# A change to a kernel

A Trainium2 kernel in raw Bass. Each change is traced through the code before it is run; then its result is given, and at the end why.

## The inputs

From the reference program:

~~~python
D_MODEL = 1024
BATCH = 1
SEQ = 256
DEPTH = 2
GRID_W = 64
CTX_LEN = 256
MIX_WIDTH = D_MODEL
RWKV_WIDTH = MIX_WIDTH // 2
CONV_WIDTH = MIX_WIDTH - RWKV_WIDTH
HEAD_SIZE = 64
RWKV_HEADS = RWKV_WIDTH // HEAD_SIZE
DECAY_LORA = 64
ICLR_LORA = 64
GATE_LORA = 128
CONV_K = 3
D_FF = 7 * D_MODEL // 2
N_EXPERTS = 8
TOP_K = 2
N_DENSE = (DEPTH + 1) // 2
N_MOE = DEPTH // 2
DN_ALPHA = (2 * DEPTH) ** 0.25
DN_BETA = (8 * DEPTH) ** -0.25
LN_EPS = 1e-5
GN_EPS = 64e-5
NORM_EPS = 1e-12
PROJ_SIZES = (RWKV_WIDTH, RWKV_WIDTH, RWKV_WIDTH, 2 * DECAY_LORA, 2 * ICLR_LORA, GATE_LORA, CONV_WIDTH, CONV_WIDTH, CONV_WIDTH)
PROJ_COLS = sum(PROJ_SIZES)
SPLIT_IDX = tuple(sum(PROJ_SIZES[:i + 1]) for i in range(len(PROJ_SIZES) - 1))
VALUE_GROUPS = (2, 8)
kernel_name = "hybrid_rwkv7_shortconv_moe_deepnorm_dit"
~~~

The reference program's inputs, by name, type and shape:

~~~text
x: float32 [1, 256, 1024]
c: float32 [1, 1024]
ctx: float32 [1, 256, 1024]
c_ctx: float32 [1024]
w_mod: float32 [2, 1024, 6144]
b_mod: float32 [2, 6144]
w_in: float32 [2, 1024, 3456]
rk_w0: float32 [2, 2, 512]
rk_w2: float32 [2, 2, 64, 512]
rk_a0: float32 [2, 2, 512]
rk_a2: float32 [2, 2, 64, 512]
rk_kk: float32 [2, 512]
rk_ka: float32 [2, 512]
rk_rk: float32 [2, 8, 64]
rk_g2: float32 [2, 128, 512]
rk_lnx_g: float32 [2, 512]
rk_lnx_b: float32 [2, 512]
conv_w: float32 [2, 3, 512]
w_out: float32 [2, 1024, 1024]
ln1_g: float32 [2, 1024]
ln1_b: float32 [2, 1024]
ln2_g: float32 [2, 1024]
ln2_b: float32 [2, 1024]
ffn_w1: float32 [1, 1024, 3584]
ffn_w3: float32 [1, 1024, 3584]
ffn_w2: float32 [1, 3584, 1024]
router_w: float32 [1, 1024, 8]
router_b: float32 [1, 8]
moe_w1: float32 [1, 8, 1024, 3584]
moe_w3: float32 [1, 8, 1024, 3584]
moe_w2: float32 [1, 8, 3584, 1024]
~~~

## The kernel

This version passes the check below. Parts that the changes do not touch are left out, as marked.

~~~python
import concourse.bass as bass
from concourse import mybir
from contextlib import ExitStack
def hybrid_kernel(nc, x, c, ctx, c_ctx, w_mod, b_mod, w_in, rk_w0, rk_w2, rk_a0, rk_a2, rk_kk, rk_ka, rk_rk, rk_g2,
                  rk_lnx_g, rk_lnx_b, conv_w, w_out, ln1_g, ln1_b, ln2_g, ln2_b, ffn_w1, ffn_w3, ffn_w2,
                  router_w, router_b, moe_w1, moe_w3, moe_w2, out):
    fp32 = mybir.dt.float32
    i32 = mybir.dt.int32
    f32r = mybir.dt.float32r
    ALU = mybir.AluOpType
    ACT = mybir.ActivationFunctionType
    AX = mybir.AxisListType
    P = 128
    L = w_mod.shape[0]
    D = x.shape[2]
    KD = D // P
    TC, TL = ctx.shape[1], x.shape[1]
    T = TC + TL
    W = rk_kk.shape[1]
    NP = W // P
    HS = 64
    NH = W // HS
# ... lines 23 to 25 left out
    NE = moe_w1.shape[1]
    DECAY = 0.6065306597126334
    ALPHA = float((2 * L) ** 0.25)
    LN_EPS, GN_EPS = 1e-5, 64e-5
# ... lines 30 to 37 left out
    with es:
        def sb(name, shape, dt=fp32):
            return es.enter_context(nc.sbuf_tensor(name, shape, dt))
        sems = {}
        def sem(name):
            if name not in sems:
                sems[name] = es.enter_context(nc.semaphore(name))
            return sems[name]
        def wait(eng, name, value):
            if isinstance(value, int) and value <= 0:
                return
            eng.wait_ge(sem(name), value)
        x_store = nc.dram_tensor("x_store", [P, KD, T], fp32).ap()
        n_slots = (NE + TL * 2 // SLOTS) * SLOTS
# ... lines 52 to 57 stand in the diff
        above = sb("above", [P, P])
        ident_c = sb("ident_c", [P, HS])
        level_c = sb("level_c", [P, 2, 6, HS])
        par = sb("par", [P, L, P])
        ccol = sb("ccol", [P, 2 * KD])
        csig = sb("csig", [P, 2 * KD])
        cs = sb("cs", [P, 2 * KD + 30])
        mc = sb("mc", [P, L, 2, 6 * KD])
        one_ka = sb("one_ka", [P, L, NP])
        qm = sb("qm", [P, 2 * NP * NT])
        qt = sb("qt", [P, 2 * NP * NT])
        e1 = sb("e1", [P, 2, NP, NT])
        e2 = sb("e2", [P, 2, NP, NT])
        fac = sb("fac", [P, 2, NP, 4])
        COLS = {}
        at = 0
        for nm, n in (("b_mod", 6 * KD), ("w0", 2 * NP), ("a0", 2 * NP), ("kk", NP), ("ka", NP), ("rk", NP),
                      ("lnxg", NP), ("lnxb", NP), ("conv", 3 * NP), ("ln1g", KD), ("ln1b", KD), ("ln2g", KD),
# ... lines 76 to 79 left out
        def pcol(l, nm, i=0):
            return par[:, l, COLS[nm] + i:COLS[nm] + i + 1]
# ... lines 82 to 87 left out
        arena = sb("arena", [P, SIZE])
# ... lines 89 to 92 left out
        def area(off, *dims):
            n = 1
            for d in dims:
                n *= d
            assert off + n <= SIZE, (off, n)
            v = arena[:, off:off + n]
            if len(dims) == 1:
                return v
            names = "abcdef"[:len(dims)]
            return v.rearrange(f"p ({' '.join(names)}) -> p {' '.join(names)}", **dict(zip(names, dims)))
        same = area(o_rest + 8192, 8, P)
        level = area(o_rest + 8192 + 8 * P, 6, P)
        tri = area(o_rest + 8192 + 14 * P, 4, P)
        X = area(o_x, KD, T)
# ... lines 107 to 109 left out
        MIX = area(o_mix, KD, T)
        xrows = area(o_mix, NT, D)
        w2z = area(o_mix, 2, 2, W)
        g2 = area(o_mix, W)
# ... lines 114 to 116 left out
        VTK = area(o_hb, NT, NP, P)
        RATE1 = area(o_hb + 2048, NP, T)
        V = area(o + 4096, NP, T)
# ... lines 120 to 123 left out
        Y = area(o + 16384, NP, T)
        CC = area(o + 18432, NP, T)
        U = area(o + 20480, NP, T)
        GD = area(o + 22528, T)
# ... lines 128 to 135 left out
        MC = area(o_stage + 3584, NP, HS)
        AR = [area(o + 23040, NP, 2, P), area(o + 24064, NP, 2, P), area(o_stage + 2560, NP, 2, P)]
        mt = area(o_mix + 1536, NP, HS)
        wk = []
        for q in range(2):
            b = o_ring + q * 6144
            wk.append({
                "S1": [area(b, 4, HS), area(b + 256, 4, HS)], "S2": [area(b + 512, 4, 2, HS), area(b + 1024, 4, 2, HS)],
                "BK": [area(b + 1536, 4, P), area(b + 2048, 4, P)], "LC": area(b + 2560, 4, HS),
                "LM": area(b + 2816, 6, 4, HS), "T": [area(b + 4352, 4, HS), area(b + 4608, 4, HS)],
                "XT": area(b + 4864, 2, 2 * P), "TF": area(b + 5376, 2, P), "ZI": area(b + 5632, 2, P),
# ... lines 147 to 153 stand in the diff
        RTB = area(o + 12288, NP, T)
        RSQ = area(o + 14336, NP, T)
        RRS = area(o + 2048, NP, T)
        FS = area(o + 16384, 2, T)
        FP = area(o + 17408, 2, T)
        FACC = area(o + 18432, KD, T)
        HT = area(o_ln, 2, T)
# ... lines 161 to 166 left out
        ps = es.enter_context(nc.psum_tensor("bank", [P, 8, 512], fp32))
        bank = [ps[:, i, :] for i in range(8)]
# ... lines 169 to 269 left out
        def halves(d):
            return (slice(0, HS), slice(HS, P)) if d == 0 else (slice(HS, P), slice(0, HS))
        def half(i):
            return slice(HS * i, HS * i + HS)
        def blk(i):
            return slice(32 * i, 32 * i + 32)
# ... lines 276 to 288 left out
                    un += st_ % 4 != 3 or i_ < 2
                    updates[l_, st_, i_] = un
        UTOT = [updates[l_, 7, 3] for l_ in range(L)]
        def CTOK(l, ct):
            both = l < L - 1 or NP <= ct < 3 * NP + 2
# ... lines 294 to 299 stand in the diff
        NC = len(CHUNKS)
        rw = sb("rw", [P, KD, NE])
        rb = sb("rb", [P, NE])
        o_m = o_ring + 14 * UNIT
        table_at = [o_m + 5888]
# ... lines 305 to 338 left out
        assert o_ring + MRING * MUNIT <= o_m and table_at[0] <= o_ln, (table_at, o_ln)
# ... lines 340 to 356 left out
        def spans(b, s):
            n = CHUNKS[s][1]
            if n == 1024:
                return [(ps[:, b:b + 2, :].rearrange("p b n -> p (b n)")[:, 0:768], slice(0, 768))]
            return [(bank[b][:, 0:n // 2], slice(0, n // 2)), (bank[b + 1][:, 0:n // 4], slice(n // 2, n // 2 + n // 4))]
        def turned(b, s):
            n = CHUNKS[s][1] // 512 * 3
            return ps[:, b:b + 2, :].rearrange("p b (f n) -> p (b f) n", n=P)[:, 0:n], n
# ... lines 365 to 398 left out
        def results(eng, i, wide, narrow):
# ... lines 400 to 403 left out
            for q in narrow:
                eng.dma_start(y[NS_A:SLOTS, 256 * q:256 * q + 256], YS[blk(q), 512:768]).then_inc(sem("m_yo"), 16)
# ... lines 406 to 418 left out
        def moe_act(act, ln_act):
# ... lines 420 to 435 left out
            def item(i, more):
# ... lines 437 to 451 left out
                act.activation(YS, ps[:, 6:8, :].rearrange("p b n -> p (b n)")[:, 0:768], ACT.Copy).then_inc(sem("m_ys"), 1)
# ... lines 453 to 472 left out
        def moe_dve(dve, ln_dve, modulate, link):
# ... lines 474 to 491 left out
            tt(chosen, one_hot[:, 0], one_hot[:, 1], ALU.add).then_inc(sem("chosen"), 1)
# ... lines 493 to 495 left out
            ps = pk(3, 3, NE)
# ... lines 497 to 548 left out
            for m in range(KD):
                dve.wait_ge(sem("m_sc"), m // 2 + 1)
                stt(out=X[:, m, TC:T], in0=pk(m // 2, 2, TL)[:, m % 2], scalar=mc[:, 1, 1, 5 * KD + m:5 * KD + m + 1],
                    in1=X[:, m, TC:T], op0=ALU.mult, op1=ALU.add).then_inc(sem("z"), 1)
            ln_dve(3, slice(TC, T))
        def moe_pe(pe, ln_pe):
            mm = nc.tensor.matmul
# ... lines 556 to 570 left out
            ps = pk(3, 3, NE)
# ... lines 572 to 575 left out
            mm(ps[:, 2], ones_t, chosen[:, 1], start=False, stop=True).then_inc(sem("rank_mm"), 1)
# ... lines 577 to 661 left out
            ln_pe(3, slice(TC, T))
            for t in range(2):
                for h in range(2):
                    n = 2 * t + h
                    for k in range(4):
                        if t == 0:
                            pe.wait_ge(sem("ln_x"), 3 * KD + 4 * h + k + 1)
                        ins = nc.tensor.transpose(bank[n][:, k * P:(k + 1) * P], X[:, 4 * h + k, TC + P * t:TC + P * (t + 1)],
# ... lines 670 to 689 left out
        def _(pool):
            pc = [0]
            def link(ins):
                pc[0] += 1
                ins.then_inc(sem("pool_chain"), 1)
                pool.wait_ge(sem("pool_chain"), pc[0])
            def blocks(b):
                n, w = P >> b, 1 << b
                v = same[:, b, :].rearrange("p (n w) -> p n w", w=w)
                link(nc.gpsimd.memset(same[:, b, :], 1.0))
# ... lines 700 to 704 left out
            link(nc.gpsimd.tensor_copy(keep[:, 0], same[:, 0, :]))
            nc.gpsimd.memset(cs[:], 0.0).then_inc(sem("consts"), 1)
            link(nc.gpsimd.memset(mean_w[:], 1.0 / D))
            link(nc.gpsimd.memset(same[:, 7, :], 1.0))
            for b in range(1, 7):
                blocks(b)
            for b in range(6):
                link(nc.gpsimd.tensor_tensor(level[:, b, :], same[:, b + 1, :], same[:, b, :], ALU.subtract))
            for i in range(2):
                link(nc.gpsimd.tensor_copy(ident_c[half(i), :], keep[half(i), 0, half(i)]))
            for i, b in ((1, 6), (2, 7)):
                link(nc.gpsimd.tensor_copy(keep[:, i], same[:, b, :]))
            for i, (base, cm, st) in enumerate(((-1, -1, 1), (-1, 1, -1), (0, -1, 1), (0, 1, -1))):
                v = tri[:, i, :]
                link(nc.gpsimd.memset(v, 1.0))
                ins = nc.gpsimd.affine_select(out=v, in_=v, compare_op=ALU.is_ge, fill=0.0, base=base,
# ... lines 721 to 726 stand in the diff
                for i in range(2):
                    link(nc.gpsimd.tensor_tensor(level_c[half(i), d], level[half(i), :, half(i)],
                                                 tri[half(i), d:d + 1, half(i)].to_broadcast([HS, 6, HS]), ALU.mult))
            pool.sem_inc(sem("consts"), 1)
            for l in range(L):
# ... lines 732 to 736 left out
                nc.gpsimd.tensor_tensor(Qflat, Qflat, qm[:].unsqueeze(2).to_broadcast([P, 2 * NP * NT, P + 1]),
# ... lines 738 to 743 left out
                for st in range(8):
                    d, cn = st // 4, 8 * l + st
                    for k in range(6):
                        for q in range(2):
                            w, n = wk[q], 2 * cn + q + 1
                            if k == 0:
                                pool.wait_ge(sem("act_lc"), n)
                                wait(pool, "dve_t0", n - 2)
                                nc.gpsimd.tensor_tensor(w["LM"][:, 0], w["LC"],
                                                        level_c[:, d, 0, None].to_broadcast([P, 4, HS]), ALU.mult) \
# ... lines 754 to 756 left out
                            nc.gpsimd.tensor_tensor(w["LM"][:, k], w["LC"],
                                                    level_c[:, d, k, None].to_broadcast([P, 4, HS]), ALU.mult) \
# ... lines 759 to 761 left out
                rtok = LTOK(l)
                pool.wait_ge(sem("bonus_in"), NP * (l + 1))
                for i, k in enumerate(list(range(NP, KD)) + list(range(NP))):
# ... lines 765 to 767 left out
                    nc.gpsimd.tensor_tensor(HL[k][:, rtok], MIX[:, k, rtok], HH[k][:, rtok], ALU.subtract) \
# ... lines 769 to 774 left out
            pool.wait_ge(sem("mix"), NP * L)
# ... lines 776 to 778 left out
        def _(act):
            def load_params(l):
                if l:
                    wait(act, "par_T", l)
                srcs = [(b_mod[l], "b_mod"), (rk_w0[l], "w0"), (rk_a0[l], "a0"), (rk_kk[l], "kk"), (rk_ka[l], "ka"),
                        (rk_rk[l], "rk"), (rk_lnx_g[l], "lnxg"), (rk_lnx_b[l], "lnxb"), (conv_w[l], "conv"),
# ... lines 785 to 801 left out
            for k in range(KD):
                act.wait_ge(sem("xT"), k + 1)
                act.activation(X[:, k, :], bank[k % 4][:], ACT.Copy).then_inc(sem("xT_act"), 1)
# ... lines 805 to 807 left out
                act.activation(mrow[:], bank[mod_bank[m]][:], ACT.Copy).then_inc(sem("mod_rows"), 1)
            def ln_act(n, tok, l, g, b):
                for k in range(KD):
                    act.wait_ge(sem("ln_d"), KD * n + k + 1)
                    if k >= 2 or n:
# ... lines 813 to 819 stand in the diff
                       .then_inc(sem("ln_x"), 1)
            def hi_parts(n):
                for k in range(KD):
                    act.wait_ge(sem("h_ready"), KD * n + k + 1)
                    act.activation(HH[k][:, :], HT[:, k % 2], ACT.Copy).then_inc(sem("h_hi"), 1)
            mod_rows(0)
            for l in range(L):
                dst = [R[:, i] for i in range(NP)] + [K[:, i] for i in range(NP)] + [V[:, i] for i in range(NP)] + \
                      [WD, AD, GD] + [CB[:, i] for i in range(NP)] + [CC[:, i] for i in range(NP)]
# ... lines 829 to 833 left out
                for ct in range(NCT):
                    if 0 <= ct - 16 < 2 * NP:
# ... lines 836 to 838 left out
                        act.activation(mrow[:], bank[6][:], ACT.Sigmoid, bias=pcol(l, "w0", i)).then_inc(sem("lora_sig"), 1)
                    if ct < len(dst):
                        act.wait_ge(sem("proj_mm"), NCT * l + ct + 1)
                        f = {3 * NP: ACT.Tanh, 3 * NP + 2: ACT.Sigmoid}.get(ct, ACT.Copy)
                        tok = CTOK(l, ct)
                        act.activation(dst[ct][:, tok], bank[ct % 4][:, tok], f).then_inc(sem("proj_act"), 1)
# ... lines 845 to 848 left out
                    if ct == 2:
                        act.wait_ge(sem("xa"), 2 * l + 1)
                        act.dma_start(x_store, X).then_inc(sem("x_out"), 16)
# ... lines 852 to 857 left out
                    if ct == NCT - 2:
                        act.wait_ge(sem("q_in"), l + 1)
                        act.activation(e1[:].rearrange("p d j t -> p (d j t)"), qm[:], ACT.Exp, scale=-DECAY)
                        act.activation(e2[:].rearrange("p d j t -> p (d j t)"), qt[:], ACT.Exp, scale=-DECAY) \
# ... lines 862 to 867 left out
                    if (ct - 12) % 3 == 0 and 0 <= (ct - 12) // 3 < NP:
                        j = (ct - 12) // 3
                        act.wait_ge(sem("kk_ss"), NP * l + j + 1)
                        act.activation(tmp_k(j), tmp_k(j), ACT.Sqrt).then_inc(sem("kk_norm"), 1)
                if l == 0:
                    mod_rows(2)
                for i in range(2 * NP):
# ... lines 875 to 878 left out
                    act.activation(tmp[:, j % 2] if d == 0 else RATE1[:, j], bank[4 + i % 3][:], ACT.Sigmoid,
                                   bias=pcol(l, "a0", d * NP + j)).then_inc(sem("lora_sig"), 1)
                act.wait_ge(sem("prep_done"), l + 1)
                act.dma_start(g2, rk_g2[l]).then_inc(sem("g2_load"), 16)
                def stage(cn, st):
# ... lines 884 to 889 left out
                    act.activation(EX[:, 2], Q[:, d, :, tj, excl], ACT.Exp, scale=s).then_inc(sem("ex"), 1)
                def corner(st, q):
# ... lines 892 to 896 left out
                    act.activation(lc, sc[:, :, :, 0:HS], ACT.Copy).then_inc(sem("act_lc"), 1)
# ... lines 898 to 901 left out
                def product(st, k):
                    cn = 8 * l + st
                    for q in range(2):
                        act.wait_ge(sem("pe_x"), (5 * cn + k - 1) * 2 + q + 1)
                        act.activation(wk[q]["XT"], ps[:, 4 * q:4 * q + 2, 0:2 * P], ACT.Copy).then_inc(sem("act_xs"), 1)
                def z_in(st, z, q):
                    act.wait_ge(sem("pe_zi"), 4 * (8 * l + st) + 2 * z + q + 1)
                    act.activation(wk[q]["ZI"], ps[:, 4 * q + 2:4 * q + 4, 2 * P:3 * P], ACT.Copy).then_inc(sem("act_zi"), 1)
                def z_out(st, z, q):
                    i = z if st < 4 else 1 - z
                    act.wait_ge(sem("pe_z"), 4 * (8 * l + st) + 2 * z + q + 1)
                    act.activation(wk[q]["ZS"][half(i)].rearrange("s h p n -> s h (p n)"),
                                   ps[half(i), 4 * q + 2:4 * q + 4, 3 * P:4 * P], ACT.Copy).then_inc(sem("act_z"), 1)
                def turned_last(st, q):
                    act.wait_ge(sem("pe_tt"), 2 * (8 * l + st) + q + 1)
                    act.activation(wk[q]["TF"], ps[:, 4 * q:4 * q + 2, P:2 * P], ACT.Copy).then_inc(sem("act_t5"), 1)
# ... lines 918 to 928 left out
                for st in range(8):
# ... lines 930 to 940 left out
                    elif st == 6:
                        act.wait_ge(sem("x_out"), 16 * (l + 1))
                        act.wait_ge(sem("ex"), 8 * (l + 1))
                        act.dma_start(X, x_store).then_inc(sem("x_in"), 16)
                    if st == 7:
                        act.wait_ge(sem("conv"), NP * (l + 1))
                        for k in range(NP, KD):
                            act.activation(HH[k][:, LTOK(l)], MIX[:, k, LTOK(l)], ACT.Copy).then_inc(sem("mix_hi"), 1)
# ... lines 949 to 963 left out
                    z_in(st, 0, 1)
                for z in range(2):
                    for q in range(2 if z else 0):
                        z_in(7, 1, q)
                    for q in range(2):
                        z_out(7, z, q)
                rtok = LTOK(l)
                act.wait_ge(sem("y_done"), YTOT[l])
                for j in range(NP):
# ... lines 973 to 981 stand in the diff
                                   scale=pcol(l, "lnxg", j)).then_inc(sem("gn_aff"), 1)
                for k in range(NP):
                    act.wait_ge(sem("mix"), NP * l + k + 1)
                    act.activation(HH[k][:, rtok], MIX[:, k, rtok], ACT.Copy).then_inc(sem("mix_hi"), 1)
                s0 = split_of[("out", l, 0)]
                for u in range(1, KD // 2):
                    split_hi(act, s0 + u)
                if l == 0:
# ... lines 990 to 993 left out
                if l == 0:
                    act.wait_ge(sem("slot_0"), 1)
                    for rows in (slot_x, slot_y):
                        act.dma_start(rows.rearrange("(i s) d -> s i d", s=SLOTS),
                                      area(o_mix, 1, D)[0:SLOTS].to_broadcast([SLOTS, n_slots // SLOTS, D])) \
# ... lines 999 to 1018 left out
                    ln_act(1, slice(0, T), 0, "ln2g", "ln2b")
            moe_act(act, ln_act)
        @block.vector
        def _(dve):
            ch = [0]
            def link(ins):
                ch[0] += 1
                ins.then_inc(sem("dve_chain"), 1)
                dve.wait_ge(sem("dve_chain"), ch[0])
# ... lines 1028 to 1033 left out
            def params(l):
                dve.wait_ge(sem("par_T"), l + 1)
                link(nc.vector.tensor_copy(par[:, l, :], bank[4][:, 0:P]))
                nc.vector.tensor_scalar(one_ka[:, l, :], par[:, l, COLS["ka"]:COLS["ka"] + NP], -1.0, 1.0,
                                        ALU.mult, ALU.add).then_inc(sem("par"), 1)
# ... lines 1039 to 1041 left out
            def mod_cols(m):
# ... lines 1043 to 1045 left out
                for i in range(4):
                    c0 = 16 * part + 8 * (i // 2) + i % 2
                    src = bank[b][:, i * P:(i + 1) * P].rearrange("p (q s) -> p q s", s=32)[:, :, 0:2]
                    bias = par[:, l, c0:c0 + 7:2].unsqueeze(2).to_broadcast([P, 4, 2])
                    dst = mc[:, l, :, c0:c0 + 7:2].rearrange("p s q -> p q s")
                    ins = nc.vector.tensor_tensor(dst, src, bias, ALU.add)
# ... lines 1052 to 1055 left out
                else:
                    c1 = KD if part == 0 else 4 * KD
                    nc.vector.tensor_scalar(mc[:, l, :, c1:c1 + KD], mc[:, l, :, c1:c1 + KD], 1.0, None, ALU.add) \
# ... lines 1059 to 1062 left out
            def modulate(l, n, shift, scale, streams, first, cut_):
                for k in range(KD):
# ... lines 1065 to 1067 left out
                    for s in streams:
                        tok = slice(TC, T) if s else slice(0, TC)
                        wait(dve, first[0], first[1] + k + 1)
                        ins = nc.vector.tensor_scalar(dst[:, tok], X[:, k, tok],
                                                      mc[:, l, s, scale * KD + k:scale * KD + k + 1],
                                                      mc[:, l, s, shift * KD + k:shift * KD + k + 1], ALU.mult, ALU.add)
# ... lines 1074 to 1079 left out
                tok = slice(TC if streams == (1,) else 0, T)
                nc.vector.tensor_scalar(X[:, :, tok], X[:, :, tok], ALPHA, None, ALU.mult).then_inc(sem("xa"), 1)
            def ln_dve(n, tok):
                dve.wait_ge(sem("ln_mean"), n + 1)
                for k in range(KD):
# ... lines 1085 to 1096 stand in the diff
                dve.wait_ge(sem("mod_cols"), 3 * l + 1)
                modulate(l, 2 * l, 0, 1, (0, 1), ("xT_act", 0) if l == 0 else ("ln_x", KD * (2 * l - 1)), True)
                s0 = split_of[("in", l, 0)]
                def conv(j):
                    stt = nc.vector.scalar_tensor_tensor
                    m, ctok = MIX[:, NP + j], LTOK(l)
                    dve.wait_ge(sem("proj_u"), NP * l + j + 1)
                    link(nc.vector.tensor_scalar(m[:, ctok], U[:, j, ctok], pcol(l, "conv", NP + j), None, ALU.mult))
# ... lines 1105 to 1108 left out
                    for tap, dst, src in ((0, 1, 0), (2, 0, 1)):
                        for mr, ur, n in rows:
                            link(stt(out=mr[:, :, dst:n - 1 + dst], in0=ur[:, :, src:n - 1 + src],
                                     scalar=pcol(l, "conv", tap * NP + j), in1=mr[:, :, dst:n - 1 + dst],
                                     op0=ALU.mult, op1=ALU.add))
                    nc.vector.tensor_tensor(m[:, ctok], m[:, ctok], CB[:, j, ctok], ALU.mult).then_inc(sem("conv"), 1)
                for ct in range(NCT):
# ... lines 1116 to 1118 left out
                    if j >= 0:
                        dve.wait_ge(sem("proj_mm"), NCT * l + ct + 1)
                        dve.wait_ge(sem("proj_act"), (5 * NP + 3) * l + 4 * NP + 3 + j + 1)
                        tok = CTOK(l, ct)
                        nc.vector.tensor_tensor(U[:, j, tok], CC[:, j, tok], bank[ct % 4][:, tok], ALU.mult) \
# ... lines 1124 to 1126 left out
                    if 0 <= ct - 16 < 2 * NP:
# ... lines 1128 to 1131 left out
                        for t in range(NT):
                            ins = nc.vector.tensor_tensor_scan(Q[:, d, j, t, 1:P + 1], ones_t,
                                                               mrow[:, t * P:(t + 1) * P], 0.0, ALU.mult, ALU.add)
# ... lines 1135 to 1140 left out
                    if (ct - 8) % 3 == 0 and 0 <= (ct - 8) // 3 < NP:
                        j = (ct - 8) // 3
                        dve.wait_ge(sem("proj_act"), (5 * NP + 3) * l + NP + j + 1)
                        nc.vector.tensor_scalar(KKN[:, j], K[:, j], pcol(l, "kk", j), None, ALU.mult) \
# ... lines 1145 to 1150 left out
                    if (ct - 13) % 3 == 0 and 0 <= (ct - 13) // 3 < NP:
                        j = (ct - 13) // 3
                        dve.wait_ge(sem("kk_norm"), NP * l + j + 1)
                        link(nc.vector.reciprocal(tmp_k(j), tmp_k(j)))
                        nc.vector.tensor_tensor(KKN[:, j], KKN[:, j], tmp_k(j), ALU.mult).then_inc(sem("kk_done"), 1)
                def rates(d, j, a):
                    dve.wait_ge(sem("lora_sig"), 4 * NP * l + 2 * NP + NP * d + j + 1)
                    ins = nc.vector.tensor_scalar(KDIR[:, d, j], a, pcol(l, "ka", j), one_ka[:, l, j:j + 1],
                                                  ALU.mult, ALU.add)
# ... lines 1160 to 1178 left out
                def stage_keys(st):
                    d, cn = st // 4, 8 * l + st
                    tok = slice(TILE(st) * P, (TILE(st) + 1) * P)
# ... lines 1182 to 1187 left out
                def stage_reads(st):
                    cn = 8 * l + st
                    tok = slice(TILE(st) * P, (TILE(st) + 1) * P)
# ... lines 1191 to 1216 left out
                        nc.vector.tensor_tensor(wk[q]["T"][cn % 2], wk[q]["T"][cn % 2],
                                                ident_c[:, None].to_broadcast([P, 4, HS]), ALU.add) \
                            .then_inc(sem("dve_t0"), 1)
                def level_t(st, k):
                    cn = 8 * l + st
                    for q in range(2):
# ... lines 1223 to 1230 left out
                        nc.vector.tensor_tensor(t_, t_, u_, ALU.add).then_inc(sem("dve_t"), 1)
                def read_out(st, z, q):
# ... lines 1233 to 1235 left out
                    tok = slice(TILE(st) * P + HS * i, TILE(st) * P + HS * i + HS)
                    dve.wait_ge(sem("pe_y"), 4 * ybefore[l, st] + 2 * z + q + 1)
                    for h in range(2):
                        y_ = Y[half(h), 2 * q:2 * q + 2, tok]
# ... lines 1240 to 1245 left out
                def state(st, z, q):
# ... lines 1247 to 1250 left out
                    if z:
                        link(nc.vector.tensor_tensor(mt[:, pq], m_, m_new, ALU.add))
                        ins = nc.vector.tensor_tensor(m_, mt[:, pq], fac[:, st // 4, pq, st % 4].unsqueeze(2)
                                                      .to_broadcast([P, 2, HS]), ALU.mult)
                    elif st % 4:
                        ins = nc.vector.tensor_tensor(m_, m_, m_new, ALU.add)
# ... lines 1257 to 1259 left out
                def bonus(j):
                    rtok = LTOK(l)
                    dve.wait_ge(sem("staged"), 8 * l + 4)
                    link(nc.vector.tensor_tensor(RTB[:, j, rtok], KDIR[:, 0, j, rtok], KDIR[:, 1, j, rtok], ALU.add))
                    nc.vector.scalar_tensor_tensor(out=RTB[:, j, rtok], in0=R[:, j, rtok], scalar=pcol(l, "rk", j),
                                                   in1=RTB[:, j, rtok], op0=ALU.mult, op1=ALU.mult) \
                      .then_inc(sem("bonus_in"), 1)
# ... lines 1267 to 1274 left out
                for st in range(8):
# ... lines 1276 to 1308 left out
                    if st >= 4:
                        bonus(st - 4)
# ... lines 1311 to 1313 left out
                        read_out(7, z, q)
                rtok = LTOK(l)
                dve.wait_ge(sem("y_done"), YTOT[l])
                for j in range(NP):
# ... lines 1318 to 1332 stand in the diff
                    link(nc.vector.tensor_tensor(RTB[:, j, rtok], V[:, j, rtok], bank[4 + j % 2][:, rtok], ALU.mult))
                    dve.wait_ge(sem("gn_aff"), NP * l + j + 1)
                    link(nc.vector.tensor_tensor(Y[:, j, rtok], Y[:, j, rtok], RTB[:, j, rtok], ALU.add))
                    dve.wait_ge(sem("gate_mm"), NP * (l + 1))
                    nc.vector.tensor_tensor(MIX[:, j, rtok], Y[:, j, rtok], bank[(6, 7, 0, 1)[j]][:, rtok], ALU.mult) \
                      .then_inc(sem("mix"), 1)
                wait(dve, "mod_cols", 3 * l + 3)
                dve.wait_ge(sem("x_in"), 16 * (l + 1))
                for ct in range(KD):
                    dve.wait_ge(sem("out_mm"), KD * l + ct + 1)
                    for s in ((0, 1) if l < L - 1 else (1,)):
                        tok = slice(TC, T) if s else slice(0, TC)
                        ins = nc.vector.scalar_tensor_tensor(out=X[:, ct, tok], in0=bank[(ct + 2) % 4][:, tok],
                                                             scalar=mc[:, l, s, 2 * KD + ct:2 * KD + ct + 1],
                                                             in1=X[:, ct, tok], op0=ALU.mult, op1=ALU.add)
                    ins.then_inc(sem("z"), 1)
                ln_dve(2 * l, LTOK(l))
                if l == 0:
                    modulate(0, 1, 3, 4, (0, 1), ("ln_x", 0), True)
                    def acc(g):
                        for m in range(KD):
# ... lines 1354 to 1357 left out
                            else:
                                if m == 0:
                                    wait(dve, "ffn_acc", KD * g)
                                nc.vector.tensor_tensor(FACC[:, m], FACC[:, m], src, ALU.add).then_inc(sem("ffn_acc"), 1)
# ... lines 1362 to 1385 left out
                    for m in range(KD):
                        for s in (0, 1):
                            tok = slice(TC, T) if s else slice(0, TC)
                            ins = nc.vector.scalar_tensor_tensor(out=X[:, m, tok], in0=FACC[:, m, tok],
                                                                 scalar=mc[:, 0, s, 5 * KD + m:5 * KD + m + 1],
                                                                 in1=X[:, m, tok], op0=ALU.mult, op1=ALU.add)
                        ins.then_inc(sem("z"), 1)
                    ln_dve(1, slice(0, T))
            moe_dve(dve, ln_dve, modulate, link)
        @block.tensor
        def _(pe):
            mm, mm_t = nc.tensor.matmul, nc.tensor.transpose
# ... lines 1398 to 1411 left out
            def mod_first():
                pe.wait_ge(sem("c_silu"), 1)
                for u in range(8):
# ... lines 1415 to 1418 left out
                    for k in range(KD):
                        ins = mm(bank[6][32 * q:32 * q + 32, 256 * half:256 * half + 256], cs[:, 2 * k:2 * k + 32], wv[:, k, :],
                                 start=(k == 0), stop=(k == KD - 1))
                    ins.then_inc(sem("mod_mm"), 1)
            def mod_step(key):
                for m, k in beside.get(key, ()):
# ... lines 1425 to 1429 left out
                    for q in range(4):
                        ins = mm(bank[mod_bank[m]][32 * q:32 * q + 32, :], cs[:, 2 * k:2 * k + 32], wv[:, q],
# ... lines 1432 to 1438 left out
                                              ident)
                ins.then_inc(sem("mod_T"), 1)
            def ln_pe(n, tok):
                for k in range(KD):
# ... lines 1443 to 1452 stand in the diff
            for l in range(L):
                n_act = 5 * NP + 3
                for ct in range(NCT):
                    key = ("in", l, ct // 2)
                    wait_split(pe, key)
                    wh, wl = split_views(key)
                    tok, col = CTOK(l, ct), slice((ct % 2) * P, (ct % 2 + 1) * P)
# ... lines 1460 to 1464 left out
                    for k in range(KD):
                        if ct == 0:
                            pe.wait_ge(sem("h_lo"), KD * 2 * l + k + 1)
                        ins = three(bank[ct % 4][:, tok], [((wh[:, k, col], wl[:, k, col]), (HH[k][:, tok], HL[k][:, tok]))],
                                    k == 0, k == KD - 1)
                    ins.then_inc(sem("proj_mm"), 1)
                    if (ct - 10) % 3 == 0 and 0 <= (ct - 10) // 3 < NP:
# ... lines 1472 to 1475 left out
                        mm(bank[4 + j % 2][:], heads, tmp_k(j), start=True, stop=True).then_inc(sem("kk_mm"), 1)
# ... lines 1477 to 1480 left out
                    if 0 <= ct - 15 < 2 * NP:
# ... lines 1482 to 1486 left out
                        mm(bank[6][:], w2z[:, 0, i // NP, i % NP * P:(i % NP + 1) * P], WD, start=True, stop=True) \
                            .then_inc(sem("lora_mm"), 1)
                def rate(i):
                    n, d, j = 4 * NP * l + 2 * NP + i, i // NP, i % NP
                    pe.wait_ge(sem("lora_sig"), n - 2 if i >= 3 else 4 * NP * l + 2 * NP)
                    mm(bank[4 + i % 3][:], w2z[:, 1, d, j * P:(j + 1) * P], AD, start=True, stop=True) \
# ... lines 1493 to 1499 left out
                for t in range(NT):
                    for j in range(NP):
                        ins = nc.tensor.transpose(bank[t][:, j * P:(j + 1) * P], V[:, j, t * P:(t + 1) * P], ident)
                    ins.then_inc(sem("vT"), 1)
                def score(st, q):
# ... lines 1505 to 1512 left out
                    for j in range(2):
                        for p in range(2):
                            for i, h in ((0, 0), (1, 1), (0, 1), (1, 0)):
                                c = 256 * p + P * j
                                ins = mm(bank[b + h][half(i), c:c + HS * nar].rearrange("s (a n) -> s a n", a=nar),
# ... lines 1518 to 1569 left out
                def enter_state(st, z, q):
                    cn, i = 8 * l + st, z if st < 4 else 1 - z
                    zi = [pk(4 * q + 2 + h, 8, HS)[half(h), 4:6] for h in range(2)]
                    y_ = [pk(4 * q + 2 + h, 8, HS)[half(h), i:4:2] for h in range(2)]
# ... lines 1574 to 1612 left out
                def read(st, z, q):
                    cn, i = 8 * l + st, z if st < 4 else 1 - z
                    w, y_ = wk[q], [pk(4 * q + 2 + h, 8, HS)[half(h), i:4:2] for h in range(2)]
                    m_, tok = pk(4 * q + 2, 8, HS), VTK[half(i), TILE(st), 2 * q:2 * q + 2]
# ... lines 1617 to 1627 left out
                    for p, h in pairs:
                        mm(m_[half(h), 4 + p], w["BK"][cn % 2][half(i), 2 + p, half(h)], tok[:, p, half(h)],
                           start=(p == 0), stop=False, skip_group_check=True)
                    for p, h in pairs:
                        ins = mm(m_[half(h), 4 + p], w["BK"][cn % 2][half(i), p, half(h)], w["ZS"][half(i), h, p],
# ... lines 1633 to 1688 left out
                    for q in range(2):
                        solve(7, z, q)
                    for q in range(2):
                        read(7, z, q)
# ... lines 1693 to 1719 stand in the diff
                    wait_split(pe, key)
                    wh, wl = split_views(key)
                    col = slice((ct % 2) * P, (ct % 2 + 1) * P)
                    if ct >= 4:
                        wait(pe, "z", 2 * KD * l + ct - 3)
                    for i in range(KD):
# ... lines 1726 to 1728 left out
                        ins = three(bank[(ct + 2) % 4][:, rtok], [((wh[:, k, col], wl[:, k, col]), (HH[k][:, rtok], HL[k][:, rtok]))],
# ... lines 1730 to 1732 left out
                if l == 0:
                    NG = FF // 256
                    s0 = split_of[("w1", 0, 0)]
                    for key, _ in splits[s0:s0 + 3 * NG]:
# ... lines 1737 to 1739 left out
                        if kind == "w2":
                            wait(pe, "ffn_glo", 2 * g + 2)
                            for m in range(KD):
                                wait(pe, "ffn_acc", KD * g + m - 2)
                                col = slice(m * P, (m + 1) * P)
# ... lines 1745 to 1750 left out
                        for f in (2 * g, 2 * g + 1):
                            wait(pe, "ffn_s" if kind == "w1" else "ffn_g", f - 1)
                            col = slice((f % 2) * P, (f % 2 + 1) * P)
# ... lines 1754 to 1762 left out
                    ln_pe(1, slice(0, T))
# ... lines 1764 to 1783 left out
~~~

## The check

Each version is built for the chip and then run in the instruction-level simulator with its race detector on. The run must end, and the outputs must be finite and agree with the reference within bounds. A version can fail by a data race, a semaphore race, a deadlock, NaN or inf, wrong values, a read of memory that it has not written, or a refusal by the build. The simulator fills memory that was never written with NaN and refuses most reads of bytes that still belong to an earlier tile.

## Change 1, to the kernel above

~~~diff
--- before.py
+++ after.py
@@ -52,6 +52,7 @@
         slot_x = nc.dram_tensor("slot_x", [n_slots, D], fp32).ap()
         slot_y = nc.dram_tensor("slot_y", [n_slots, D], fp32).ap()
         mean_w = sb("mean_w", [P, P])
+        spread = sb("spread", [P, P])
         keep = sb("keep", [P, 3, P])
         ident, heads, ones_t = keep[:, 0, :], keep[:, 1, :], keep[:, 2, :]
         tri_c = sb("tri_c", [P, 4, HS])
@@ -147,7 +148,7 @@
                 "ZS": area(b + 5888, 2, 2, HS)})
         o_ln = SIZE - 2048
         SQ = area(o_ln, 2, T)
-        RSTD = area(o_ln + 1024, T)
+        var_t = area(o_ln + 1024, T)
         mrow = sb("mrow", [P, 512])
         par_rows = area(o_rest, P)
         crow = area(o_rest + P, P)[0:2 * KD]
@@ -294,6 +295,9 @@
             return slice(0, T) if both else slice(TC, T)
         def LTOK(l):
             return slice(TC, T) if l == L - 1 else slice(0, T)
+        def quarter(tok, q):
+            n = (tok.stop - tok.start) // 4
+            return slice(tok.start + n * q, tok.start + n * q + n)
         def tmp_k(j):
             return tmp[:, j % 2]
         NI = NE + TL * 2 // SLOTS
@@ -721,6 +725,12 @@
                                               pattern=[[st, P]], channel_multiplier=cm)
                 link(ins)
             link(nc.gpsimd.tensor_copy(above[:], tri[:, 0]))
+            link(nc.gpsimd.memset(spread[:], 1.0 / 16))
+            of_head = same[:, 4, :].rearrange("p (q h n) -> p q h n", q=4, h=2)[:, :, :, 0]
+            for q in (1, 2, 3):
+                link(nc.gpsimd.tensor_tensor(of_head[:, 0], of_head[:, 0], of_head[:, q], ALU.add))
+            by_head = spread[:].rearrange("p (h n) -> p h n", h=2)
+            link(nc.gpsimd.tensor_tensor(by_head, by_head, of_head[:, 0].unsqueeze(2).to_broadcast([P, 2, HS]), ALU.mult))
             for i in range(2):
                 link(nc.gpsimd.tensor_copy(tri_c[half(i)], tri[half(i), :, half(i)]))
             for d in range(2):
@@ -813,7 +823,8 @@
                         wait(act, "ln_vmm", KD * n + k - 1)
                     act.activation(SQ[:, k % 2, tok], X[:, k, tok], ACT.Square).then_inc(sem("ln_sq"), 1)
                 act.wait_ge(sem("ln_ve"), n + 1)
-                act.activation(RSTD[:, tok], RSTD[:, tok], ACT.Sqrt).then_inc(sem("ln_std"), 1)
+                w = (tok.stop - tok.start) // 4
+                act.activation(var_t[:, 0:w], var_t[:, 0:w], ACT.Sqrt).then_inc(sem("ln_std"), 1)
                 for k in range(KD):
                     act.wait_ge(sem("ln_norm"), KD * n + k + 1)
                     act.activation(X[:, k, tok], X[:, k, tok], ACT.Identity, bias=pcol(l, b, k), scale=pcol(l, g, k)) \
@@ -973,9 +984,9 @@
                     act.wait_ge(sem("gn_d"), NP * l + j + 1)
                     act.activation(RSQ[:, j, rtok], Y[:, j, rtok], ACT.Square).then_inc(sem("gn_sq"), 1)
                 split_hi(act, split_of[("out", l, 0)])
-                for j in range(NP):
-                    act.wait_ge(sem("gn_ve"), NP * l + j + 1)
-                    act.activation(RRS[:, j, rtok], RRS[:, j, rtok], ACT.Sqrt).then_inc(sem("gn_std"), 1)
+                act.wait_ge(sem("gn_ve"), l + 1)
+                act.activation(var_t[:, 0:rtok.stop - rtok.start], var_t[:, 0:rtok.stop - rtok.start], ACT.Sqrt) \
+                   .then_inc(sem("gn_std"), 1)
                 for j in range(NP):
                     act.wait_ge(sem("gn_norm"), NP * l + j + 1)
                     act.activation(Y[:, j, rtok], Y[:, j, rtok], ACT.Identity, bias=pcol(l, "lnxb", j),
@@ -1085,12 +1096,14 @@
                     nc.vector.tensor_tensor(X[:, k, tok], X[:, k, tok], bank[4][:, tok], ALU.subtract) \
                       .then_inc(sem("ln_d"), 1)
                 wait(dve, "ln_vmm", KD * (n + 1))
-                nc.vector.tensor_scalar(RSTD[:, tok], bank[5][:, tok], LN_EPS, None, ALU.add).then_inc(sem("ln_ve"), 1)
+                w = (tok.stop - tok.start) // 4
+                nc.vector.tensor_scalar(var_t[:, 0:w], bank[5][:, 0:w], LN_EPS, 32.0 * 32.0, ALU.add, ALU.mult).then_inc(sem("ln_ve"), 1)
                 dve.wait_ge(sem("ln_std"), n + 1)
-                link(nc.vector.reciprocal(RSTD[:, tok], RSTD[:, tok]))
+                nc.vector.reciprocal(var_t[:, 0:w], var_t[:, 0:w]).then_inc(sem("ln_inv"), 1)
                 wait(dve, "ln_sq", KD * (n + 1))
+                dve.wait_ge(sem("ln_rstd"), n + 1)
                 for k in range(KD):
-                    nc.vector.tensor_tensor(X[:, k, tok], X[:, k, tok], RSTD[:, tok], ALU.mult).then_inc(sem("ln_norm"), 1)
+                    nc.vector.tensor_tensor(X[:, k, tok], X[:, k, tok], bank[4][:, tok], ALU.mult).then_inc(sem("ln_norm"), 1)
             mod_cols(0)
             dve.wait_ge(sem("consts"), 2)
             for l in range(L):
@@ -1318,15 +1331,16 @@
                     dve.wait_ge(sem("gn_mm"), NP * l + j + 1)
                     nc.vector.scalar_tensor_tensor(out=Y[:, j, rtok], in0=bank[j % 2][:, rtok], scalar=-1.0 / HS,
                                                    in1=Y[:, j, rtok], op0=ALU.mult, op1=ALU.add).then_inc(sem("gn_d"), 1)
+                dve.wait_ge(sem("gn_vmm"), NP * (l + 1))
+                var_ = var_t[:, 0:rtok.stop - rtok.start]
+                nc.vector.tensor_scalar(var_, bank[2][:, 0:rtok.stop - rtok.start], 1.0 / HS, GN_EPS, ALU.mult, ALU.add) \
+                  .then_inc(sem("gn_ve"), 1)
+                dve.wait_ge(sem("gn_std"), l + 1)
+                nc.vector.reciprocal(var_, var_).then_inc(sem("gn_inv"), 1)
                 for j in range(NP):
-                    dve.wait_ge(sem("gn_vmm"), NP * l + j + 1)
-                    nc.vector.tensor_scalar(RRS[:, j, rtok], bank[2 + j % 2][:, rtok], 1.0 / HS, GN_EPS, ALU.mult, ALU.add) \
-                      .then_inc(sem("gn_ve"), 1)
-                for j in range(NP):
-                    dve.wait_ge(sem("gn_std"), NP * l + j + 1)
-                    link(nc.vector.reciprocal(RRS[:, j, rtok], RRS[:, j, rtok]))
                     dve.wait_ge(sem("gn_sq"), NP * l + j + 1)
-                    nc.vector.tensor_tensor(Y[:, j, rtok], Y[:, j, rtok], RRS[:, j, rtok], ALU.mult) \
+                    dve.wait_ge(sem("gn_rstd"), NP * l + j + 1)
+                    nc.vector.tensor_tensor(Y[:, j, rtok], Y[:, j, rtok], bank[2 + j % 2][:, rtok], ALU.mult) \
                       .then_inc(sem("gn_norm"), 1)
                 for j in range(NP):
                     dve.wait_ge(sem("bonus_mm"), NP * l + j + 1)
@@ -1443,10 +1457,17 @@
                     pe.wait_ge(sem("z"), KD * n + k + 1)
                     ins = mm(bank[4][:, tok], mean_w[:], X[:, k, tok], start=(k == 0), stop=(k == KD - 1))
                 ins.then_inc(sem("ln_mean"), 1)
+                w = (tok.stop - tok.start) // 4
                 for k in range(KD):
                     pe.wait_ge(sem("ln_sq"), KD * n + k + 1)
-                    mm(bank[5][:, tok], mean_w[:], SQ[:, k % 2, tok], start=(k == 0), stop=(k == KD - 1)) \
-                        .then_inc(sem("ln_vmm"), 1)
+                    for q in range(4):
+                        ins = mm(bank[5][blk(q), 0:w], mean_w[:, 0:32], SQ[:, k % 2, quarter(tok, q)], start=(k == 0),
+                                 stop=(k == KD - 1))
+                    ins.then_inc(sem("ln_vmm"), 1)
+                pe.wait_ge(sem("ln_inv"), n + 1)
+                for q in range(4):
+                    ins = mm(bank[4][:, quarter(tok, q)], ones_t[blk(q), :], var_t[blk(q), 0:w], start=True, stop=True)
+                ins.then_inc(sem("ln_rstd"), 1)
             mod_first()
             mod_turn(0)
             pe.wait_ge(sem("consts"), 2)
@@ -1693,27 +1714,37 @@
                 rtok = LTOK(l)
                 pe.wait_ge(sem("y_done"), YTOT[l])
                 pe.wait_ge(sem("state_done"), UTOT[l])
+                w = (rtok.stop - rtok.start) // 4
                 for j in range(NP):
                     if j >= 2:
                         wait(pe, "gn_d", NP * l + j - 1)
                     mm(bank[j % 2][:, rtok], heads, Y[:, j, rtok], start=True, stop=True).then_inc(sem("gn_mm"), 1)
                 for j in range(NP):
                     pe.wait_ge(sem("gn_sq"), NP * l + j + 1)
-                    if j >= 2:
-                        wait(pe, "gn_ve", NP * l + j - 1)
-                    mm(bank[2 + j % 2][:, rtok], heads, RSQ[:, j, rtok], start=True, stop=True).then_inc(sem("gn_vmm"), 1)
+                    for q in range(4):
+                        ins = mm(bank[2][blk(q), w * j:w * j + w], keep[:, 1, 48:80], RSQ[:, j, quarter(rtok, q)], start=True,
+                                 stop=True)
+                    ins.then_inc(sem("gn_vmm"), 1)
                 pe.wait_ge(sem("g2_load"), 16 * (l + 1))
                 pe.wait_ge(sem("gn_d"), NP * (l + 1))
                 for j in range(NP):
                     mm(bank[(6, 7, 0, 1)[j]][:, rtok], g2[:, j * P:(j + 1) * P], GD[:, rtok], start=True, stop=True) \
                         .then_inc(sem("gate_mm"), 1)
+                pe.wait_ge(sem("gn_inv"), l + 1)
+                for j in range(NP):
+                    if j >= 2:
+                        wait(pe, "gn_norm", NP * l + j - 1)
+                    for q in range(4):
+                        ins = mm(bank[2 + j % 2][:, quarter(rtok, q)], spread[blk(q), :], var_t[blk(q), w * j:w * j + w], start=True,
+                                 stop=True)
+                    ins.then_inc(sem("gn_rstd"), 1)
                 for j in range(NP):
                     pe.wait_ge(sem("bonus_in"), NP * l + j + 1)
                     if j >= 2:
                         wait(pe, "mix", NP * l + j - 1)
                     mm(bank[4 + j % 2][:, rtok], heads, RTB[:, j, rtok], start=True, stop=True) \
                         .then_inc(sem("bonus_mm"), 1)
-                pe.wait_ge(sem("gn_ve"), NP * (l + 1))
+                pe.wait_ge(sem("gn_norm"), NP * (l + 1))
                 pe.wait_ge(sem("xa"), 2 * l + 1)
                 for ct in range(KD):
                     key = ("out", l, ct // 2)
~~~

### Trace

1. Hunks in order.
- `spread` [128,128] fp32 is added (512 B per partition).
- `RSTD` becomes `var_t`, the same arena bytes at `o_ln + 1024`, T wide.
- `quarter(tok, q)` cuts a token slice in four.
- Pool: `spread` is built, and `same[:, 4]` is edited in place.
- ACT layer norm: Sqrt on `var_t[:, 0:w]`. ACT group norm: one Sqrt on `var_t`, with `gn_ve` and `gn_std` counted once per layer.
- DVE layer norm: variance from bank 5 columns 0:w, scale 1024, `ln_inv`, wait `ln_rstd`, product with bank 4. DVE group norm: one pass from bank 2, `gn_inv`, wait `gn_rstd`, banks 2/3 as factor.
- PE layer norm: column-tiled variance into bank 5, K=32 broadcast into bank 4, sems `ln_inv`, `ln_rstd`. PE group norm: the same with banks 2 and 3; the last `gn_ve` wait becomes `gn_norm`.

2. Shapes. T = 512 and TC = 256. A full slice gives w = 128 with quarters 0:128 up to 384:512; slice(256,512) gives w = 64 with quarters 256:320 up to 448:512. In group norm NP = 4, so `w * j` ends at 512 or 256, which equals `rtok.stop - rtok.start`. All of it fits one 2 KiB bank and `var_t`.

3. Is `spread` right? `same[:, 4]` is built by `blocks(4)` with w = 16, ones where p//16 equals c//16. `of_head[:, q, h]` is column 32q+16h, so it is 1 where p//16 = 2q+h. Adding q = 1, 2, 3 into q = 0 gives 1 where (p//16)%2 = h. `by_head` then holds 1/16 on columns 64h to 64h+63 for those rows. Row 5: head 0 columns; row 20: head 1; row 100 (100//16 = 6): head 0. Every step is inside `link`, so cores do not run ahead of each other. All operands are SBUF, legal for this engine.

4. Does the edit of `same[:, 4]` damage a later reader? `level` was already computed from `same` before, and `keep` takes blocks 0, 6 and 7. The printed code after it reads `level` and `tri` only. `pool.sem_inc(sem("consts"), 1)` comes after the links, and PE has `pe.wait_ge(sem("consts"), 2)` before its layers, so `spread` and `keep` are written before the layers on PE read them. Closed.

5. Layer norm values. `mean_w[:, 0:32]` against `SQ` quarter q puts 32 equal rows of variance into `bank[5][blk(q), 0:w]`. DVE forms (v + eps)·1024, Sqrt gives 32σ, and the reciprocal gives 1/(32σ). `ones_t[blk(q), :]` sums 32 rows and returns 1/σ on all 128 partitions at quarter q. Bank 4 over `tok` is covered fully.

6. Do the `start` flags in bank 5 spoil each other? For k = 0 the four matmuls each start in their own quadrant. The Trainium skill's PSUM page makes the zero region bank × quadrant, so groups in different quadrants are independent. k = 1 to 7 accumulate with the bit set. The `ln_vmm` increment sits on q = 3, and matmuls complete in order by the TensorE page, so n·8+k+1 covers all four. SQ reuse at k waits for `ln_vmm` 8n+k-1, still sound.

7. Layer norm ordering, n = 0. PE's bank 4 rewrite waits `ln_inv` ≥ 1. That reciprocal waited `ln_std`, which ACT raised after `ln_ve`, which followed `ln_vmm` 8, which followed `ln_sq` 8 and so `ln_d` 8. All reads of the mean in bank 4 are over. DVE waits `ln_rstd` ≥ 1 before any product. `var_t` goes DVE, ACT, DVE, PE, each with a wait. The dropped `link` is covered by `ln_rstd`.
Could PE's new stall on `ln_inv` close a cycle? Between `ln_sq` and `ln_std`, ACT waits only on `ln_ve`; DVE waits only on `ln_vmm` and `ln_std`. No edge leads back to later PE work.

8. Bank 4 stays live longer, up to the last `ln_norm`. Who writes it next? Projections use `bank[ct % 4]` and wait `h_lo`, which comes after modulate, after `ln_x`; the final transposes use banks 0 to 3. Dense FFN bank choices and `mod_bank` stand in left-out lines, so nothing is shown for them.

9. Group norm values. `keep[:, 1, 48:80]` is columns 48 to 79 of `heads`: 16 columns of head 0 and 16 of head 1. Row r of each quadrant therefore holds head 0 for r < 16, else head 1, matching `spread` row for row. `1/HS` and GN_EPS, Sqrt and reciprocal follow, and the sum of 16 rows times 1/16 returns the right rate for each head half.

10. Group norm ordering. `gn_vmm` reaches 4(l+1), DVE reads bank 2, raises `gn_ve` = l+1, ACT raises `gn_std` = l+1, DVE raises `gn_inv` = l+1. PE then writes bank 2 for j = 0, safe through `gn_inv`, and bank 3 for j = 1. j = 2 waits `gn_norm` 4l+1 (the read of bank 2 by j = 0), and j = 3 waits 4l+2. DVE's norm j waits `gn_rstd` 4l+j+1, so j = 0 can proceed while PE waits: no cycle. Gate matmuls in 6, 7, 0, 1 precede and wait only `gn_d` and `g2_load`. The output phase starts in banks 2 and 3 after `gn_norm` 4(l+1), so those reads are over. Other waits on `gn_ve` in left-out lines are not shown.

11. `var_t` shared between both norms. Layer norm 0 writes it after DVE waited `gn_rstd` 4, so PE's reads ended. Group norm of l = 1 writes it after DVE waited `ln_rstd` for the earlier norms. `HT` and `SQ` end at `o_ln + 1024`, just below it, and the printed assert holds the MoE tables at or below `o_ln`.

12. Operand legality. Outputs at partitions 0/32/64/96 with 32 columns match `mod_first`. The K=32 operands start at 0/32/64/96 in both `lhsT` and `rhs`, positions the TensorE page allows. Every DVE product has one PSUM input.

13. Row tiles. The broadcasts issue q = 0 to 3 back to back from four different row tiles into one bank on all quadrants, in bank 4 and in banks 2 and 3. The Trainium skill's PSUM page warns that writes from different row tiles into one bank × quadrant can collide on silicon. The columns are disjoint, so no two writes touch the same bytes, and PE matmuls start and complete in program order. `score` by contrast sends `h` to `bank[b + h]`. This is a real hardware hazard; whether the check's detector models two writes of one engine as a bank conflict is not shown.

14. Do the four `start=True` broadcasts lose data? Each clears bits of the whole bank, not data, and none of the four accumulates. The earlier quarters stay readable. The same holds for the four j groups in bank 2 of `gn_vmm`.

15. Weighing. Values, counts, aliases and cross-engine orders close. The riskiest new access is the row-tiled broadcast of step 13, a possible conflict; against the simulator it is covered by disjoint columns and PE order, and DVE reads only after `dve.wait_ge(sem("ln_rstd"), n + 1)`. Next comes the longer life of bank 4 near unseen FFN lines. The forecast is a pass, with a bank conflict as the main alternative.

Verdict before the run: it passes the check (chance of passing: 70 in 100).

### Result

The version failed with a data race.

~~~text
PsumBankConflict: PSUM bank conflict (core 0): PE WRITE(bank) and the earlier PE WRITE(bank) both use PSUM bank 2, partitions 0-31, and nothing orders them: the earlier instruction is PE instruction #3636 and engine PE is only synchronized with PE instructions through #3631. PSUM collision: two Tensor Engine matmuls from different row tiles (stationary operands at SBUF partitions 0 and 32, tiling mode 32x128) write the same PSUM bank quadrant (partitions 0-127 and 0-127) without ordering. The PE array runs different row tiles of one tiling mode concurrently; on trn2 this is NRT error 1004 (PSUM_COLLISION) at 4 or more fp32 columns per matmul and silently wrong sums at 1-2 columns.
Prior Instruction I-10615 :  PE Matmult wait:S[gn_inv]>=1 out=[dt.float32@bank_set+1024:[[4096, 128], [1, 128]]] in=[dt.float32@arena_set+48944:[[49968, 32], [1, 128]], dt.float32@spread_set:[[128, 32], [1, 128]]] start_tensor_calc=True stop_tensor_calc=True tile_size=(32, 128) tile_position=(0, 0) 
Current Instruction I-10616 :  PE Matmult out=[dt.float32@bank_set+1152:[[4096, 128], [1, 128]]] in=[dt.float32@arena_set+1647920:[[49968, 32], [1, 128]], dt.float32@spread_set+4096:[[128, 32], [1, 128]]] start_tensor_calc=True stop_tensor_calc=True tile_size=(32, 128) tile_position=(32, 0) 
~~~

## Trying a fix

Step 13 found it. Instructions I-10615 and I-10616 are quarters 0 and 1 of the `gn_rstd` broadcast, j = 0: row tiles 0 and 32, bank 2, no wait between. The `ln_rstd` broadcast repeats the slip in bank 4. Each quarter must wait for its predecessor's completion.

~~~diff
--- before.py
+++ after.py
@@ -1102,5 +1102,5 @@
                 nc.vector.reciprocal(var_t[:, 0:w], var_t[:, 0:w]).then_inc(sem("ln_inv"), 1)
                 wait(dve, "ln_sq", KD * (n + 1))
-                dve.wait_ge(sem("ln_rstd"), n + 1)
+                dve.wait_ge(sem("ln_rstd"), 4 * (n + 1))
                 for k in range(KD):
                     nc.vector.tensor_tensor(X[:, k, tok], X[:, k, tok], bank[4][:, tok], ALU.mult).then_inc(sem("ln_norm"), 1)
@@ -1340,5 +1340,5 @@
                 for j in range(NP):
                     dve.wait_ge(sem("gn_sq"), NP * l + j + 1)
-                    dve.wait_ge(sem("gn_rstd"), NP * l + j + 1)
+                    dve.wait_ge(sem("gn_rstd"), 4 * (NP * l + j + 1))
                     nc.vector.tensor_tensor(Y[:, j, rtok], Y[:, j, rtok], bank[2 + j % 2][:, rtok], ALU.mult) \
                       .then_inc(sem("gn_norm"), 1)
@@ -1467,6 +1467,7 @@
                 pe.wait_ge(sem("ln_inv"), n + 1)
                 for q in range(4):
-                    ins = mm(bank[4][:, quarter(tok, q)], ones_t[blk(q), :], var_t[blk(q), 0:w], start=True, stop=True)
-                ins.then_inc(sem("ln_rstd"), 1)
+                    wait(pe, "ln_rstd", 4 * n + q)
+                    mm(bank[4][:, quarter(tok, q)], ones_t[blk(q), :], var_t[blk(q), 0:w], start=True, stop=True) \
+                        .then_inc(sem("ln_rstd"), 1)
             mod_first()
             mod_turn(0)
@@ -1736,7 +1737,7 @@
                         wait(pe, "gn_norm", NP * l + j - 1)
                     for q in range(4):
-                        ins = mm(bank[2 + j % 2][:, quarter(rtok, q)], spread[blk(q), :], var_t[blk(q), w * j:w * j + w], start=True,
-                                 stop=True)
-                    ins.then_inc(sem("gn_rstd"), 1)
+                        wait(pe, "gn_rstd", 4 * (NP * l + j) + q)
+                        mm(bank[2 + j % 2][:, quarter(rtok, q)], spread[blk(q), :], var_t[blk(q), w * j:w * j + w], start=True,
+                           stop=True).then_inc(sem("gn_rstd"), 1)
                 for j in range(NP):
                     pe.wait_ge(sem("bonus_in"), NP * l + j + 1)
~~~

Every quarter now increments on completion, and the next one waits for that count, so no two row tiles write at once. DVE waits for four counts per broadcast: 4(n+1) and 4(4l+j+1). PE waits only on its own earlier matmuls, so no cycle arises, and no semaphore or space is added. The remaining risk is a fault that this one hid, most likely bank 4's longer life beside left-out writers. Chance of passing: 82 in 100.

The patched version passed the check.

The run confirms that ordering the quarters clears the conflict; the patched version was not run on a chip. It cures the fault and gives up overlap between row tiles. "Each quarter must wait for its predecessor's completion" is too strong: only writes from different row tiles of one tiling mode to one bank × quadrant need order. Quarter 0 of j = 1 writes bank 3 while its predecessor wrote bank 2, so the conflict does not call for its wait. No run tested the `ln_rstd` hunks alone.

## Why change 1 failed

The rule is the one that step 13 quotes from the Trainium skill's PSUM page: row tiles may not write one bank × quadrant at the same time, and software has to order them. Before the change no rate was broadcast by PE: DVE took the reciprocal on all 128 partitions of `RSTD` and `RRS`, and the sums behind them contracted all 128 rows. A run on a chip would meet the same fault: the PSUM page measured the collision error at four or more fp32 columns per matmul, and these quarters write 64 or 128.

The trace in hindsight. Step 15 went wrong. Step 13 had found the exact lines and the rule, and step 15 set them aside as "covered by disjoint columns and PE order". Disjoint columns do not help, since the PSUM page counts by bank × quadrant. Order of start and end does not help either: the TensorE page has matmuls of different row groups running concurrently, about 4 ns apart. Step 13 left open whether the detector models two writes of one engine; the check does name a race detector, and `score`, which the step itself cited, spreads `h` over `bank[b + h]`. Step 15 then ranked a certain conflict as a possible one.

Step 10's "safe through `gn_inv`" is false as it stands: that wait orders PE's writes to bank 2 for j = 0 after the earlier DVE read, and those writes are the ones that collide with each other. Steps 7 and 10 ordered engines against each other and never the four matmuls of one loop. The layer-norm half of step 13's finding was not run as a failure of its own; the patched version orders it too.

To carry over. When a change issues matmuls from different row tiles of one tiling mode (here `blk(q)` on both operands), check that those issued without a wait between them do not write one PSUM bank × quadrant; disjoint columns and PE program order do not separate them, while a wait on the earlier matmul's completion does.
